# A change to a kernel

A Trainium2 kernel in raw Bass. Each change is traced through the code before it is run; then its result is given, and at the end why.

## The inputs

From the reference program:

~~~python
D_MODEL = 1024
BATCH = 1
SEQ = 256
DEPTH = 2
D_CONV = D_MODEL // 2
D_POOL = D_MODEL // 2
CONV_K = 31
POOL_WINDOWS = (2, 4, 8, 16)
N_POOL_GROUPS = len(POOL_WINDOWS)
POOL_GROUP = D_POOL // N_POOL_GROUPS
POOL_OUT_GROUP = D_MODEL // N_POOL_GROUPS
N_BRANCHES = 2
D_IN = 2 * D_CONV + D_POOL + N_BRANCHES * D_MODEL
N_EXPERT_GROUPS = 4
EXPERTS_PER_GROUP = 8
N_EXPERTS = N_EXPERT_GROUPS * EXPERTS_PER_GROUP
TOP_K = 2
D_EXPERT = D_MODEL // 4
N_MOD = 6
EPS = 1e-6
HEAD_DIM = 64
N_HEADS = D_MODEL // HEAD_DIM
SWA_Q_HEADS = N_HEADS // 2
SWA_KV_HEADS = max(1, SWA_Q_HEADS // 4)
MOBA_HEADS = N_HEADS - SWA_Q_HEADS
SWA_WIDTH = SWA_Q_HEADS * HEAD_DIM
SWA_KV_WIDTH = SWA_KV_HEADS * HEAD_DIM
MOBA_WIDTH = MOBA_HEADS * HEAD_DIM
MIX_WIDTH = SWA_WIDTH + MOBA_WIDTH
IN_COLS = SWA_WIDTH + 2 * SWA_KV_WIDTH + 3 * MOBA_WIDTH
SWA_WINDOW = 128
SWA_BLOCK = 128
MOBA_BLOCK = 256
MOBA_TOPK = 3
MOBA_Q_CHUNK = 128
T5_BUCKETS = 32
T5_MAX_DIST = 128
N_MOD_2 = 9
def setup_inputs(seed=0):
    out = dict(first_inputs(seed))
    for name, value in second_inputs(seed + 1).items():
        if name != "x":
            out[name + "_2"] = value
    return out
def setup_inputs(seed=0):
    import zlib
    import numpy as np
    out = dict(_drawn_inputs(seed))
    spreads = {}
    factors = {'conv_b': 4.547,
     'conv_ln_g': 3.743,
     'conv_ln_b': 7.085,
     'b_conv_out': 5.677,
     'b_router_group': 27.118,
     'b_router_expert': 6.597,
     'mix_b_in_2': 5.396,
     'attn_sinks_2': 4.4,
     'group_gain_2': 7.184,
     'ada_b_2': 2.836}
    for name, (base, spread) in spreads.items():
        noise = np.random.default_rng([zlib.crc32(name.encode()), seed]).standard_normal(out[name].shape)
        drawn = base * np.exp(spread * noise) if base else spread * noise
        out[name] = __import__('jax').numpy.asarray(drawn.astype(out[name].dtype))
    for name, factor in factors.items():
        out[name] = (out[name] * factor).astype(out[name].dtype)
    return out
~~~

## The kernel

This version passes the check below. Parts that the changes do not touch are left out, as marked.

~~~python
import itertools
import math
from contextlib import ExitStack
import numpy as np
import concourse.bass as bass
from concourse import mybir
F32 = mybir.dt.float32
F32R = mybir.dt.float32r
ALU = mybir.AluOpType
ACT = mybir.ActivationFunctionType
X = mybir.AxisListType.X
P = 128
T = 256
D = 1024
KD = D // P
# ... lines 16 to 28 left out
NE = GRP * EPG
NL = GRP + NE
HD = 64
NH = 16
SWA = 8
WIN = 128
BUCKETS = 32
MAX_DIST = 128
NEG = -1e30
UNITS_FF = 2816 // 256
RING = 4
BUF = 3 * KD * 256
COLS = 768
AC = COLS // P
ARENA = 10560
# ... lines 44 to 49 stand in the diff
EXPERT_1 = [16 + e for e in range(28)] + [45, 46, 48, 50]
AHEAD_1 = [44, 47, 49]
AHEAD_AT = {26: 0, 29: 1, 30: 2}
AHEAD_SUM = {28: 0, 30: 1, 31: 2}
UNITS_1 = 48
ADA_2 = [None] * AHEAD + [5 + 2 * i for i in range(9)]
FFN_2A = [3, 4] + [6 + 2 * i for i in range(9)]
MIX_2, OUT_2 = [23, 24, 25], [26, 27, 28]
AHEAD_2 = [29, 31, 32]
FFN_2B = [30] + [33 + e for e in range(10)]
UNITS_2 = 40
assert UNITS_1 % RING == 0 and UNITS_2 % RING == 0
PIECE = 1024
SPLITS = 3
PIECES_FF = 6 * UNITS_FF
# ... lines 65 to 80 left out
NAMES = ("vec_t vec ada_acc ada_sum ada_mod sq sum std rstd hn h proj ev v conv ln1 lnc lnq ln2 lnd lnr lnz lns "
         "upad pooled yb_t yb ya_t ya mix o_t xm log_t log ada_part lexp pad ht_t ht sel rank route gath_t gath "
# ... lines 83 to 86 left out
def build(nc, a, out, scratch):
    with ExitStack() as ctx:
# ... lines 89 to 92 left out
        ring = sb("ring", [P, RING, BUF])
# ... lines 94 to 102 left out
        bias = sb("bias", [P, NH, T])
        acc = sb("acc", [P, 2, COLS])
# ... lines 105 to 107 left out
        ones = sb("ones", [P, P])
# ... lines 109 to 114 left out
        cvec = sb("cvec", [P, 2 * KD])
# ... lines 116 to 122 left out
        before = sb("before", [P, P])
        ahead = sb("ahead", [P, AHEAD * AC])
# ... lines 125 to 129 left out
        ps = ctx.enter_context(nc.psum_tensor("ps", [P, 8, 512], F32))
# ... lines 131 to 188 left out
        first_in, consts, init_t, init_v, bias_w, bias_r, bias_m, out_s, out_e, fin = (
            sem(n) for n in "first_in consts init_t init_v bias_w bias_r bias_m out_s out_e fin".split())
        arrived, all_in, layer_go = sem("arrived"), sem("all_in"), sem("layer_go")
        cleared = [sem(n) for n in NAMES] + [sem(n) for n in ("act_own", "dve_own", "pool_own", "pe_own")]
        S = Named(**{n: s for n, s in zip(NAMES, cleared)})
# ... lines 194 to 208 left out
        def wait_landed(eng, blk, l, unit, extra=0, parts=(0, 1)):
            for part in parts:
                eng.wait_ge(landed[unit % RING][part], (turn(blk, l, unit) + extra + 1) * (32, 16)[part])
        def release(eng, unit, parts=(0, 1)):
            for part in parts:
                eng.sem_inc(free[unit % RING][part], 1)
        def units_in(u):
            return u - 1 if u >= AHEAD else 1
        def boundary(eng, own, n, clears=False):
            eng.drain().then_inc(arrived, 1)
            if clears:
                eng.wait_ge(arrived, (n + 1) * 4)
                eng.sem_inc(all_in, 1)
# ... lines 222 to 227 left out
        def w3(unit):
            return ring[:, unit % RING, :].rearrange("p (g k n) -> p g k n", g=3, k=KD)
        def wada(unit):
            return ring[:, unit % RING, :].rearrange("p (k n) -> p k n", k=KD)
        def wdown(unit):
            return ring[:, unit % RING, 2 * KD * 256:].rearrange("p (c n) -> p c n", c=2)
# ... lines 234 to 261 left out
        def _(sp):
            def acquire(blk, l, unit, extra=0, parts=(0, 1)):
                for part in parts:
                    sp.wait_ge(free[unit % RING][part], turn(blk, l, unit) + extra + 1)
            def send(unit, i, dst, src):
                sp.dma_start(dst, src).then_inc(landed[unit % RING][i // 2], 16)
# ... lines 268 to 270 left out
            def ada_columns(unit, w, l, cols):
                for i, (k0, k1) in enumerate(THIRDS):
                    send(unit, i, wada(unit)[:, k0:k1, :], kpn(w[bass.ds(l, 1)], cols, k0, k1))
            def ada_unit(blk, l, w, u, extra=0, col=None):
                unit = (ADA_1, ADA_2)[blk][u]
                acquire(blk, l, unit, extra)
                ada_columns(unit, w, l, slice(u * COLS, (u + 1) * COLS) if col is None else bass.ds(col, COLS))
            def ahead_unit(blk, l, u):
                unit = (AHEAD_1, AHEAD_2)[blk][u]
                cols = slice(u * COLS, (u + 1) * COLS)
                with sp.If(l < L - 1):
# ... lines 282 to 285 left out
                with sp.Else():
# ... lines 287 to 289 left out
                    else:
                        sp.sem_inc(landed[unit % RING][0], 32)
                        sp.sem_inc(landed[unit % RING][1], 16)
            def group_unit(blk, l, unit, w, groups):
                acquire(blk, l, unit)
                wl = w[bass.ds(l, 1)]
# ... lines 296 to 304 left out
            def expert_unit(blk, l, unit, e, extra=0):
                acquire(blk, l, unit, extra, (0,))
                n = KD * 256
                for g, w in enumerate((a.w_expert_gate, a.w_expert_up)):
                    send(unit, g, ring[:, unit % RING, g * n:(g + 1) * n], w[bass.ds(l, 1), bass.ds(e, 1)].rearrange(
                        "a b (p k) n -> p (a b k n)", k=KD))
                acquire(blk, l, unit, extra, (1,))
                send(unit, 2, ring[:, unit % RING, 2 * n:], a.w_expert_down[bass.ds(l, 1), bass.ds(e, 1)].rearrange(
                    "a b (p c) n -> p (a b c n)", c=2))
            def ffn_unit(l, f, unit, e, extra=0):
                acquire(1, l, unit, extra, (0,))
                for g, w in enumerate((a.ffn_w_gate_2, a.ffn_w_up_2)):
                    send(unit, g, w3(unit)[:, g], w[bass.ds(l, 1), f, :, bass.ds(e * 256, 256)].rearrange(
                        "a (k p) n -> p (a k) n", p=P))
                acquire(1, l, unit, extra, (1,))
                send(unit, 2, wdown(unit), a.ffn_w_down_2[bass.ds(l, 1), f, bass.ds(e * 256, 256), :].rearrange(
                    "a (k p) n -> p (a k) n", p=P))
            def rows_1(l):
                lc = bass.ds(l, 1)
                def rows(name, src):
                    at, n = ROWS_1[name]
                    sp.dma_start(stg[at:at + n, 0, :], src[lc, :].rearrange("a (k p) -> (a k) p", p=P)
                                 ).then_inc(rows_in, 16)
                rows("norm1", a.mixer_norm_g)
                rows("ada", a.b_ada)
                rows("conv_b", a.conv_b)
                rows("ln_g", a.conv_ln_g)
                rows("ln_b", a.conv_ln_b)
                rows("out_b", a.b_conv_out)
                rows("pool_s", a.pool_scale)
                rows("norm2", a.ffn_norm_g)
                sp.dma_start(stg[0:TAPS * KC, 1, :], a.conv_w[lc].rearrange("a j (c p) -> (a j c) p", p=P)
                             ).then_inc(rows_in, 16)
            def rows_2(l):
                lc = bass.ds(l, 1)
                def put(dst, src):
                    sp.dma_start(dst, src).then_inc(rows_in, 16)
# ... lines 342 to 352 left out
            def next_rows(blk, l):
                with sp.If(l < L - 1):
                    sp.wait_ge(rows_read, l + L * blk + 1)
                    (rows_1, rows_2)[blk](nc.s_assert_within(l + 1, 1, L - 1, skip_runtime_bounds_check_because=
                                                             "this way is taken only where l < L - 1"))
                if blk == 0:
                    with sp.Else():
                        sp.wait_ge(rows_read, L)
                        rows_2(0)
            xin = tA.rearrange("p k t -> p (k t)").rearrange("p (h d) -> p h d", h=TH)
            sp.dma_start(stg[0:8, 0, :], a.c[0].rearrange("(k p) -> k p", p=P)).then_inc(first_in, 16)
            sp.dma_start(stg[8:16, 0, :], a.c_2[0].rearrange("(k p) -> k p", p=P)).then_inc(first_in, 16)
            sp.dma_start(stg[16:24, 0, :], a.final_norm_g.rearrange("(k p) -> k p", p=P)).then_inc(first_in, 16)
            sp.dma_start(rt[0:BUCKETS, 0:NH], a.rel_bias_2).then_inc(first_in, 16)
            sp.dma_start(rt[0:BUCKETS, 16:16 + 384], a.bucket_onehot).then_inc(first_in, 16)
            sp.dma_start(gb.rearrange("p k t -> p (k t)")[0:NH, 0:384], a.mask).then_inc(first_in, 16)
            sp.dma_start(xin, a.x[0].rearrange("(h p) d -> p h d", p=P)).then_inc(first_in, 16)
# ... lines 370 to 382 stand in the diff
                lc = bass.ds(l, 1)
                sp.dma_start(wr[:, :, 0:GRP], a.w_router_group[lc].rearrange("a (k p) n -> p (a k) n", p=P)
                             ).then_inc(small[0], 16)
                sp.dma_start(wr[:, :, GRP:NL], a.w_router_expert[lc].rearrange("a (k p) n -> p (a k) n", p=P)
                             ).then_inc(small[0], 16)
                sp.dma_start(rb[:, 0:GRP], a.b_router_group[lc, :].to_broadcast([P, GRP])).then_inc(small[0], 16)
                sp.dma_start(rb[:, GRP:NL], a.b_router_expert[lc, :].to_broadcast([P, NE])).then_inc(small[0], 16)
                for u in range(1, 5):
                    group_unit(0, l, WIN_1[u], a.w_in, WIN_GROUPS[u])
                ada_unit(0, l, a.w_ada, 3)
                acquire(0, l, BRANCH_1)
                wo = ring[:, BRANCH_1 % RING, 0:4 * D].rearrange("p (k n) -> p k n", k=KC)
                for half in range(2):
                    cols = slice(half * 512, half * 512 + 512)
                    send(BRANCH_1, half, wo[:, :, cols], kpn(a.w_conv_out[lc], cols, 0, KC))
                send(BRANCH_1, 2, ring[:, BRANCH_1 % RING, 4 * D:5 * D].rearrange("p (g n) -> p g n", g=KC),
                     a.pool_w[lc].rearrange("a g p n -> p (a g) n"))
                for u in (4, 5):
                    ada_unit(0, l, a.w_ada, u)
                for j in range(2):
                    group_unit(0, l, OUT_1[j], a.w_out, [2 * j, 2 * j + 1])
                for u in (6, 7):
                    ada_unit(0, l, a.w_ada, u)
                with sp.Fori(0, NE // RING - 1) as i:
# ... lines 407 to 414 left out
            with sp.Fori(0, L) as l:
                ffn_unit(l, 0, FFN_2A[0], 0)
                ffn_unit(l, 0, FFN_2A[1], 1)
                sp.wait_ge(layer_go, l + L + 2)
                lc = bass.ds(l, 1)
                def put(dst, src):
                    sp.dma_start(dst, src).then_inc(small[1], 16)
# ... lines 422 to 427 left out
                with sp.Fori(0, 2) as i:
                    for j in range(4):
                        ada_unit(1, l, a.ada_w_2, 3 + j, i * 2, (i * 4 + 3 + j) * COLS)
                        ffn_unit(l, 0, FFN_2A[2 + j], i * 4 + 2 + j, i * 2)
                ada_unit(1, l, a.ada_w_2, 11)
# ... lines 433 to 440 left out
                for u in range(1, AHEAD):
                    ahead_unit(1, l, u)
                with sp.Fori(0, 2) as i:
# ... lines 444 to 449 left out
            sp.wait_ge(out_e, 4)
            otile = tA.rearrange("p k t -> p (k t)").rearrange("p (h d) -> p h d", h=TH)
            sp.dma_start(out[0].rearrange("(h p) d -> p h d", p=P), otile).then_inc(fin, 16)
            sp.wait_ge(fin, 16)
        @block.tensor
        def _(pe):
# ... lines 456 to 463 left out
            def sum_squares(n, parts=1, bank=2, order=range(KD)):
                for i, k in enumerate(order):
# ... lines 466 to 468 left out
                    last = mm(ps[:, bank, half * T:half * T + T], ones[:], tA[:, k, :],
                              start=(i % per == 0), stop=(i % per == per - 1))
                last.then_inc(S.sum, 1)
            def ada_sum(n, slot, bank, col=0):
                pe.wait_ge(S.ada_acc, n + 1)
                for c in range(AC):
                    last = mm(ps[:, bank, col + c:col + c + 1], acc[:, slot, c * P:(c + 1) * P], ones[:, 0:1],
                              start=True, stop=True)
                last.then_inc(S.ada_sum, 1)
            def vectors(n_a, n_b):
# ... lines 479 to 481 left out
                pe.sem_inc(rows_read, 1)
            def thrice(dst, slot, n, w, v_hi, v_lo, start, stop):
                hi, lo = (w(split_part(slot, part, n)) for part in range(2))
                mm(dst, hi, v_hi, start=start, stop=False, skip_group_check=True)
                mm(dst, hi, v_lo, start=False, stop=False, skip_group_check=True)
                return mm(dst, lo, v_hi, start=False, stop=stop, skip_group_check=True)
# ... lines 488 to 511 left out
            def free_after(s, count, unit):
                pe.wait_ge(s, count)
                release(pe, unit)
            def experts(l, nw):
# ... lines 516 to 596 left out
                for e in range(NE):
# ... lines 598 to 603 left out
                    if e == 1:
                        ada_sum(7 - AHEAD, (7 - AHEAD) % 2, 3)
                    if e in AHEAD_SUM:
                        u = AHEAD_SUM[e]
                        ada_sum(8 - AHEAD + u, (8 - AHEAD + u) % 2, 3, u * AC)
                    if e and e % EPG == 0:
                        scatter(e // EPG - 1)
                scatter(GRP - 1)
            for b in range(3):
                release(pe, b)
            pe.wait_ge(first_in, 16 * 7)
            pe.wait_ge(consts, 4)
            pe.transpose(ps[:, 4, 0:24], stg[0:24, 0, :], ident[0:24, 0:24]).then_inc(init_t, 1)
            mm(ps[0:NH, 5, 0:384], rt[0:BUCKETS, 0:NH], rt[0:BUCKETS, 16:400], start=True, stop=True
               ).then_inc(init_t, 1)
            for k in range(KD):
                for hf in range(TH):
                    at = k * T + hf * P
                    last = pe.transpose(ps[:, at // 512, at % 512:at % 512 + P],
                                        tA.rearrange("p k t -> p (k t)")[:, hf * D + k * P:hf * D + (k + 1) * P],
                                        ident[:])
            last.then_inc(init_t, 1)
            pe.wait_ge(init_v, 4)
            pe.wait_ge(bias_r, 32)
            for i in range(NH // 2):
                if i >= 4:
                    pe.wait_ge(bias_m, i - 3)
                mm(ps[:, 4 + i % 4, :], act[:].rearrange("p a b t -> p (a b t)")[:, 0:P],
# ... lines 632 to 639 stand in the diff
                pe.wait_ge(rows_in, (l + 1) * (16 * ROW_LOADS))
                vectors(NR_1, TAPS * KC)
                def ada_later(u):
                    pe.wait_ge(S.ada_mod, units_in(u - 1))
                    ada_sum(u - AHEAD, (u - AHEAD) % 2, 5)
                for i in range(14):
                    u, g = divmod(i, 3)
                    unit = WIN_1[u]
                    if g != 1:
                        wait_landed(pe, 0, l, unit, parts=(g // 2,))
                    if i == 13:
                        wait_landed(pe, 0, l, unit, parts=(1,))
                    if i == 4:
                        pe.wait_ge(S.v, 1)
# ... lines 654 to 670 left out
                    if g == 2 or i == 13:
                        pe.wait_ge(S.proj, i + 1)
                        release(pe, unit)
                    if i == 11:
                        for c in range(KC):
                            pe.wait_ge(S.conv, c + 1)
                            last = mm(ps[:, 6, 0:T], ones[:], cv[:, c, :], start=(c == 0), stop=(c == KC - 1))
                        last.then_inc(S.ln1, 1)
                    elif i == 12:
                        for c in range(KC):
                            pe.wait_ge(S.lnq, c + 1)
                            last = mm(ps[:, 7, 0:T], ones[:], sg[:, c, :], start=(c == 0), stop=(c == KC - 1))
# ... lines 683 to 686 left out
                pw = ring[:, BRANCH_1 % RING, 4 * D:5 * D].rearrange("p (g n) -> p g n", g=KC)
# ... lines 688 to 693 left out
                wo = ring[:, BRANCH_1 % RING, 0:4 * D].rearrange("p (k n) -> p k n", k=KC)
# ... lines 695 to 703 left out
                release(pe, BRANCH_1)
                ada_later(4)
                pe.wait_ge(S.mix, 4)
                for j in range(4):
# ... lines 708 to 714 left out
                    if j % 2:
                        pe.wait_ge(S.o_t, j + 1)
                        release(pe, unit)
# ... lines 718 to 740 left out
                mm(ps[:, 4, GRP:2 * GRP], ones[:], og[:, 0, :], start=False, stop=True)
                mm(ps[:, 4, 2 * GRP:3 * GRP], ones[:], og[:, 0, :], start=True, stop=False)
                mm(ps[:, 4, 2 * GRP:3 * GRP], ones[:], og[:, 1, :], start=False, stop=True).then_inc(S.rank, 1)
# ... lines 744 to 785 left out
            with pe.Fori(0, L) as l:
# ... lines 787 to 789 left out
                for f in range(2):
                    base, pb = UNITS_FF * f, PIECES_FF * f
                    if f:
                        ada_sum(9, 1, 3, 0)
# ... lines 794 to 803 left out
                    with pe.Fori(0, 2) as i:
                        for j in range(4):
# ... lines 806 to 808 left out
                            if f == 0:
                                pe.wait_ge(S.ada_mod, i * 4 + j + units_in(2))
                                ada_sum(i * 4 + j, j % 2, 3)
                    pe.wait_ge(S.prod, base + 10)
                    gate_up(58, pb + 58)
                    if f:
                        ada_sum(10, 0, 3, AC)
                        ada_sum(11, 1, 3, 2 * AC)
# ... lines 817 to 851 left out
                    release(pe, m0)
# ... lines 853 to 859 left out
                    release(pe, m1)
# ... lines 861 to 868 left out
                    release(pe, m2)
                    ada_sum(8, 0, 7)
# ... lines 871 to 879 left out
                    for i in range(NH + 3):
                        if i < NH:
# ... lines 882 to 887 left out
                        if 0 <= t < NH:
# ... lines 889 to 911 left out
                    for c in range(KD):
# ... lines 913 to 918 left out
                        if c in (3, 5, 7):
                            pe.wait_ge(S.mm, 9 + c + 1)
                            release(pe, unit)
# ... lines 922 to 930 left out
        def _(eng):
            own = Own(eng, act_own)
            act_ = nc.scalar.activation
            def square(k, src):
                act_(tA[:, k, :], src, ACT.Square).then_inc(S.sq, 1)
# ... lines 936 to 947 left out
            def root(n, width=D, bank=2, cols=T):
                eng.wait_ge(S.sum, n + 1)
                act_(std[:, 0:cols], ps[:, bank, 0:cols], ACT.Sqrt, bias=eps[:, 0:1], scale=1.0 / width
                     ).then_inc(S.std, 1)
            tables = itertools.count()
            def table(kind):
                n = next(tables) % 16
                act_(none[:, n:n + 1], eps[:], kind)
            def shift(p, at, mods, split=False, k0=0, k1=KD):
                if k0 == 0:
                    eng.wait_ge(S.ada_mod, units_in(mods - 1))
                for k in range(k0, k1):
                    eng.wait_ge(S.hn, KD * p + k + 1)
                    act_(hsp[:, 0, k, :] if split else h[:, k, :], h[:, k, :], ACT.Identity,
                         bias=mod[:, at + k:at + k + 1]).then_inc(S.h, 1)
            def xk(k):
                return x[:, k, :]
            def high(at, count, l, unit, n, extra=0):
# ... lines 966 to 969 left out
                act_(split_part(at % SPLITS, 0, n), piece(unit, n), ACT.Identity).then_inc(S.whi, 1)
            def gate_silu(slot, count):
                eng.wait_ge(S.wused, count)
                act_(silu[:, slot, :, :], ps[:, 0:2, 0:T], ACT.Silu).then_inc(S.sil, 1)
            def high_act(slot, count, pieces=None):
# ... lines 975 to 977 left out
                act_(asp[:, slot, 0], silu[:, slot, :, :], ACT.Identity).then_inc(S.ph, 1)
            def gather(nw):
                for w in range(nw):
                    eng.wait_ge(S.gt_t, w + 1)
                    for j in range(2):
                        act_(gselT[:, w, 2 * j:2 * j + 2, :], ps[:, 6 + j, :].rearrange("p (g t) -> p g t", g=2),
                             ACT.Identity).then_inc(S.gt, 1)
                    for k in range(KD):
                        eng.wait_ge(S.gath_t, w * KD + k + 1)
                        act_(hsg[:, 0, k, :] if nw == 1 else hg[:, w, k, :], ps[:, k % 4, :], ACT.Identity
                             ).then_inc(S.gath, 1)
            def experts(l, nw):
                def silu_slots(e):
                    eng.wait_ge(S.wused, up_piece(e, 3) + 1)
                    if nw == 1:
                        act_(silu_1[:, e % 2, :], ps[:, e % 2, 0:256], ACT.Silu).then_inc(S.sil, 1)
                        return
                    for w in range(nw):
                        last = act_(silu[:, e % 2, w, :], ps[:, w, 0:256], ACT.Silu)
                    last.then_inc(S.sil, 1)
                def high_parts(n0, n1):
                    for n in range(n0, min(n1, PIECES_1) if nw == 1 else n0):
# ... lines 1000 to 1004 left out
                        act_(high_piece(n % HIGHS, j), piece(EXPERT_1[e], j), ACT.Identity).then_inc(S.whi, 1)
                def results(e):
                    eng.wait_ge(S.wused, down_piece(e, 1) + 1)
                    for w in range(nw):
                        last = act_(yg[:, w, :].rearrange("p (n m) -> p n m", n=2), ps[:, 4 + 2 * w:6 + 2 * w, :],
                                    ACT.Identity)
                    last.then_inc(S.yg, 1)
                high_parts(0, up_piece(0, 3) + HIGHS)
                for e in range(NE):
                    done = up_piece(e, 3) + HIGHS
                    silu_slots(e)
                    high_parts(done, done + 2)
                    if e and e % EPG == 0:
                        results(e - 1)
                    high_parts(done + 2, up_piece(e + 1, 1) + HIGHS)
                    eng.wait_ge(S.at_t, e + 1)
                    if nw == 1:
                        act_(act_r[:, e % 2, 0, :], ps[:, 2, 0:2 * P], ACT.Identity).then_inc(S.at, 1)
                    else:
                        act_(actT[:, e % 2, 0:nw], ps[:, 2, 0:nw * 256].rearrange("p (w c n) -> p w c n", w=nw, c=2),
                             ACT.Identity).then_inc(S.at, 1)
                    high_parts(max(done + 2, up_piece(e + 1, 1) + HIGHS), up_piece(e + 1, 3) + HIGHS)
                results(NE - 1)
            eng.wait_ge(init_t, 1)
            act_(cvec[:], ps[:, 4, 0:16], ACT.Silu).then_inc(init_v, 1)
            eng.wait_ge(init_v, 1)
# ... lines 1031 to 1036 stand in the diff
                squares(xk)
                root(0, bank=6)
                table(ACT.Sigmoid)
                shift(0, 0, 3)
                for pair in range(2):
                    eng.wait_ge(S.proj, 2 + 2 * pair)
                    act_(sg[:, 2 * pair:2 * pair + 2, :], ps[:, 1 + 2 * pair, :].rearrange("p (c t) -> p c t", c=2),
                         ACT.Sigmoid).then_inc(S.ev, 1)
                for pair in range(2):
                    eng.wait_ge(S.proj, 5 + pair)
                    eng.wait_ge(S.upad, 1)
                    act_(upad[:, 2 * pair:2 * pair + 2, UPAD:], ps[:, pair, :].rearrange("p (c t) -> p c t", c=2),
                         ACT.Identity).then_inc(S.ev, 1)
                for i in range(6, 14):
                    eng.wait_ge(S.proj, i + 1)
                    gate, j = (ga, i - 6) if i < 10 else (gb, i - 10)
                    act_(gate[:, 2 * j:2 * j + 2, :], ps[:, i % 4, :].rearrange("p (c t) -> p c t", c=2),
                         ACT.Sigmoid).then_inc(S.ev, 1)
                    if i == 11:
                        for c in range(KC):
                            eng.wait_ge(S.lnc, c + 1)
                            act_(sg[:, c, :], cv[:, c, :], ACT.Square).then_inc(S.lnq, 1)
                        table(ACT.Sqrt)
                    elif i == 12:
                        eng.wait_ge(S.ln2, 1)
                        act_(std[:, 0:T], ps[:, 7, 0:T], ACT.Sqrt, bias=eps[:, 0:1], scale=1.0 / DC
# ... lines 1063 to 1065 left out
                for c in range(KC):
                    eng.wait_ge(S.lnz, c + 1)
                    act_(cv[:, c, :], cv[:, c, :], ACT.Silu, bias=row(vA, ROWS_1, "ln_b", c),
# ... lines 1069 to 1074 left out
                for j in range(4):
                    eng.wait_ge(S.ht_t, j + 1)
                    act_(tA.rearrange("p k t -> p (k t)")[:, j * 512:(j + 1) * 512], ps[:, j, :], ACT.Identity
                         ).then_inc(S.ht, 1)
                eng.wait_ge(S.log, 1)
                act_(rt[:, 80:88], rt[:, 72:80], ACT.Exp).then_inc(S.lexp, 1)
                eng.wait_ge(S.log, 2)
                act_(rt[:, 90:92], rt[:, 88:90], ACT.Exp).then_inc(S.lexp, 1)
# ... lines 1083 to 1099 left out
            with eng.Fori(0, L) as l:
# ... lines 1101 to 1103 left out
                for f in range(2):
# ... lines 1105 to 1166 left out
                    for n, (dst, c0, bank, name) in enumerate(tiles):
                        eng.wait_ge(S.mm, n + 1)
                        cs = range(1 if name == "k" else 2)
                        for c in cs:
                            last = act_(dst[:, c0 + c, :], ps[:, bank, c * T:(c + 1) * T], ACT.Identity,
                                        bias=row(vB, ROWS_3, name, c0 + c))
                        last.then_inc(S.qk, 1)
                    eng.wait_ge(small[1], (l + 1) * (16 * SMALL_2))
                    for i in range(NH + 3):
                        if i < NH:
                            st = stat[:, i % 4, :]
                            eng.wait_ge(S.nm, i + 1)
                            act_(pr[:, i % 4, 0:T], sc[:, i % 4, 0:T], ACT.Exp, bias=st[:, 2:3], accum_out=st[:, 4:5])
                            last = act_(pr[:, i % 4, T:384], sc[:, i % 4, T:384], ACT.Exp, bias=st[:, 3:4],
                                        accum_out=st[:, 5:6])
                            if i < SWA:
                                own(last)
                                last = act_(st[:, 6:8], st[:, 2:4], ACT.Exp, bias=sinks[:, i:i + 1])
                            last.then_inc(S.e, 1)
                        if i == NH:
                            table(ACT.Sqrt)
                        t = i - 2
                        if 0 <= t < NH:
# ... lines 1190 to 1192 left out
                            act_(pt[:, t % 2, :], ps[:, 6 + t % 2, 0:384], ACT.Identity).then_inc(S.pt, 1)
                        t = i - 3
                        if t >= 0 and t % 2:
                            eng.wait_ge(S.pv, t + 1)
                            act_(yT[:, t // 2, :], ps[:, t // 2 % 2, 0:T], ACT.Identity).then_inc(S.y, 1)
# ... lines 1198 to 1205 left out
            for j in range(4):
                eng.wait_ge(out_s, j + 1)
                act_(tA.rearrange("p k t -> p (k t)")[:, j * 512:(j + 1) * 512], ps[:, j, :], ACT.Identity
                     ).then_inc(out_e, 1)
        @block.vector
        def _(eng):
            v_ = nc.vector
            own = Own(eng, dve_own)
            def ada_unit(blk, l, unit, n, slot, cond, extra=0, k0=0, k1=KD):
                w = wada(unit)
                if k0 == 0:
                    wait_landed(eng, blk, l, unit, extra)
                    if isinstance(n, int) and n >= 2:
                        eng.wait_ge(S.ada_sum, n - 1)
                for k in range(k0, k1):
                    if k == 0:
                        last = v_.tensor_scalar(acc[:, slot, :], w[:, 0, :], cond[:, 0:1], None, ALU.mult)
                    else:
                        eng.wait_ge(S.ada_part, n * (KD - 1) + k)
                        last = v_.scalar_tensor_tensor(acc[:, slot, :], w[:, k, :], cond[:, k:k + 1],
                                                       acc[:, slot, :], ALU.mult, ALU.add)
                    last.then_inc(S.ada_part if k < KD - 1 else S.ada_acc, 1)
                if k1 == KD:
                    eng.wait_ge(S.ada_acc, n + 1)
                    release(eng, unit)
            def ada_mod(u, bias_at, bank):
                eng.wait_ge(S.ada_sum, u - AHEAD + 1)
                v_.tensor_tensor(mod[:, bass.ds(u * AC, AC)], ps[:, bank, 0:AC], vA[:, bass.ds(u * AC + bias_at, AC)],
                                 ALU.add).then_inc(S.ada_mod, 1)
            def mod_ahead(bias_at):
                n = AHEAD * AC
                v_.tensor_tensor(mod[:, 0:n], ahead[:], vA[:, bias_at:bias_at + n], ALU.add).then_inc(S.ada_mod, 1)
            def keep_ahead(n, bank):
                eng.wait_ge(S.ada_sum, n)
                v_.tensor_copy(ahead[:], ps[:, bank, 0:AHEAD * AC]).then_inc(S.ada_mod, 1)
# ... lines 1241 to 1243 left out
            def gains(scale_at, gain):
                own(v_.scalar_tensor_tensor(gs[:], mod[:, scale_at:scale_at + KD], 1.0, gain, ALU.add, ALU.mult))
            def normalize(n, k0=0, k1=KD):
# ... lines 1247 to 1249 left out
                for k in range(k0, k1):
                    v_.scalar_tensor_tensor(h[:, k, :], x[:, k, :], gs[:, k:k + 1], rstd[:, 0:T], ALU.mult, ALU.mult
                                            ).then_inc(S.hn, 1)
            def low(at, count, unit, n):
# ... lines 1254 to 1256 left out
                if n in (3, 5):
                    eng.wait_ge(S.wlo, count + 1)
                    release(eng, unit, (n // 4,))
            def product(slot, count):
                eng.wait_ge(S.sil, count)
                v_.tensor_tensor(silu[:, slot, :, :], silu[:, slot, :, :], ps[:, 0:2, T:2 * T], ALU.mult
# ... lines 1263 to 1265 left out
                v_.tensor_tensor(asp[:, slot, 1], silu[:, slot, :, :], asp[:, slot, 0].bitcast(F32), ALU.subtract
                                 ).then_inc(S.act, 1)
            def low_tokens(p, at, n, k0, k1):
                for k in range(k0, k1):
                    eng.wait_ge(S.h, KD * n + k + 1)
                    v_.scalar_tensor_tensor(hsp[:, 1, k, :], h[:, k, :], mod[:, at + k:at + k + 1],
                                            hsp[:, 0, k, :].bitcast(F32), ALU.add, ALU.subtract
                                            ).then_inc(S.hl, 1)
            def copy_vectors(n_a, n_b):
                eng.wait_ge(S.vec_t, 1)
                own(v_.tensor_copy(vA[:, 0:n_a], ps[:, 4, 0:n_a]))
                own(v_.tensor_copy(vB[:, 0:n_b], ps[:, 4, 128:128 + n_b]))
                own.wait()
            v_.memset(ones[:], 1.0).then_inc(consts, 1)
            v_.memset(eps[:], EPS).then_inc(consts, 1)
# ... lines 1281 to 1301 stand in the diff
                def ada1(u):
                    ada_unit(0, l, ADA_1[u], u - AHEAD, (u - AHEAD) % 2, cvec)
                def mod1(u):
                    ada_mod(u, ROWS_1["ada"][0], 5)
                v_.memset(vpad[:, :, 0:PAD], 0.0)
                with eng.If(l < L - 1):
                    v_.tensor_copy(cnext[:], cvec[:, 0:KD])
                with eng.Else():
                    v_.tensor_copy(cnext[:], cvec[:, KD:2 * KD])
                copy_vectors(NR_1, TAPS * KC)
                mod_ahead(ROWS_1["ada"][0])
                eng.wait_ge(S.ada_mod, units_in(2))
                gains(8, row(vA, ROWS_1, "norm1", 0, KD))
                invert(0)
                normalize(0)
                def glu(pair):
                    eng.wait_ge(S.ev, 1 + pair)
                    v_.tensor_tensor(vpad[:, 2 * pair:2 * pair + 2, PAD:], sg[:, 2 * pair:2 * pair + 2, :],
                                     ps[:, 2 * pair, :].rearrange("p (c t) -> p c t", c=2), ALU.mult
                                     ).then_inc(S.v, 1)
                    eng.wait_ge(S.v, pair + 1)
                def conv(c):
                    own(v_.tensor_scalar(cv[:, c, :], vpad[:, c, 0:T], vB[:, c:c + 1],
                                         row(vA, ROWS_1, "conv_b", c), ALU.mult, ALU.add))
                    for j in range(1, TAPS):
                        own.wait()
                        last = v_.scalar_tensor_tensor(cv[:, c, :], vpad[:, c, j:j + T],
                                                       vB[:, j * KC + c:j * KC + c + 1], cv[:, c, :],
                                                       ALU.mult, ALU.add)
# ... lines 1331 to 1339 left out
                for c in range(KC):
                    v_.scalar_tensor_tensor(cv[:, c, :], ps[:, 6, 0:T], -1.0 / DC, cv[:, c, :], ALU.mult, ALU.add
# ... lines 1342 to 1345 left out
                for c in range(KC):
                    v_.tensor_tensor(cv[:, c, :], cv[:, c, :], rstd[:, 0:T], ALU.mult).then_inc(S.lnz, 1)
                mod1(3)
                for j in range(KD):
                    eng.wait_ge(S.yb_t, j // 2 + 1)
                    v_.scalar_tensor_tensor(gb[:, j, :], ps[:, j // 2, j % 2 * T:j % 2 * T + T],
                                            row(vA, ROWS_1, "pool_s", j), gb[:, j, :], ALU.mult, ALU.mult
                                            ).then_inc(S.yb, 1)
                ada1(4)
                for j in range(KD):
                    eng.wait_ge(S.ya_t, j // 2 + 1)
                    v_.scalar_tensor_tensor(ga[:, j, :], ps[:, j // 2, j % 2 * T:j % 2 * T + T],
                                            row(vA, ROWS_1, "out_b", j), ga[:, j, :], ALU.add, ALU.mult
# ... lines 1359 to 1362 left out
                for j in range(KD):
                    eng.wait_ge(S.o_t, j // 2 + 1)
                    v_.scalar_tensor_tensor(x[:, j, :], ps[:, j // 2, j % 2 * T:j % 2 * T + T],
                                            mod[:, 16 + j:17 + j], x[:, j, :], ALU.mult, ALU.add
# ... lines 1367 to 1393 left out
                def first_of(dst, values, top, c, tmp, n):
                    own.link(v_.tensor_tensor(tmp, values, wide(top, n), ALU.is_equal))
                    for hf in range(TH):
                        own(v_.scalar_tensor_tensor(tmp[:, hf, :], tmp[:, hf, :], -64.0, iota[:, 0:n],
                                                    ALU.mult, ALU.add))
# ... lines 1399 to 1405 left out
                for hf in range(TH):
                    own(v_.tensor_tensor(lg[:, hf, :], ps[:, 4, hf * NL:(hf + 1) * NL], rb[:], ALU.add))
# ... lines 1408 to 1412 left out
                eng.sem_inc(S.sel, 1)
                for hf in range(TH):
                    for g in range(GRP):
                        own(v_.tensor_scalar(sel[:, hf, g, :], lg[:, hf, GRP + g * EPG:GRP + (g + 1) * EPG],
                                             og[:, hf, g:g + 1], None, ALU.mult))
                eng.wait_ge(S.rank, 1)
                own(v_.tensor_reduce(rt[:, 296:297], ps[:, 4, 2 * GRP:3 * GRP], X, ALU.max))
                own.link(v_.tensor_tensor(rank, ps[:, 4, 0:2 * GRP].rearrange("p (h n) -> p h n", h=TH), og, ALU.mult))
                own(v_.tensor_copy(most[0:1, 0:1], rt[0:1, 296:297]))
                own.link(v_.tensor_reduce(r1, rank, X, ALU.add))
                own.link(v_.tensor_tensor(rank, og, iota[:, 0:GRP].unsqueeze(1).to_broadcast([P, TH, GRP]), ALU.mult))
                own.link(v_.tensor_reduce(r2, rank, X, ALU.add))
                own.link(v_.scalar_tensor_tensor(r2, r2, float(P), r1, ALU.mult, ALU.add))
                for w in range(WINDOWS_MAX):
                    own.link(v_.tensor_scalar(slot[:, w, :], r1, float(P), -8192.0 if w == 0 else 8192.0,
                                              ALU.is_ge, ALU.mult))
                    own.link(v_.scalar_tensor_tensor(slot[:, w, :], r2, -float(P) * w - (8192.0 if w else 0.0),
                                                     slot[:, w, :], ALU.add, ALU.add))
# ... lines 1431 to 1434 left out
                own.link(v_.tensor_reduce(tin, sel.rearrange("p h g e -> p h e g"), X, ALU.add))
                own.link(v_.tensor_reduce(m1, tin, X, ALU.max))
                first_of(o1, tin, m1, c1, cand, EPG)
                own.link(v_.scalar_tensor_tensor(tin, o1, -3e38, tin, ALU.mult, ALU.add))
# ... lines 1439 to 1442 left out
                own.link(v_.tensor_reduce(gsum, eg.rearrange("p (h n) -> p h n", h=TH), X, ALU.add))
                own.link(v_.scalar_tensor_tensor(wa, e2, 1.0, gsum, ALU.add, ALU.mult))
                own.link(v_.reciprocal(wa, wa))
                own.link(v_.tensor_tensor(wb, wa, e2, ALU.mult))
                for hf in range(TH):
                    own.link(v_.tensor_scalar(cm8[:, hf, :], o1[:, hf, :], wa[:, hf:hf + 1], None, ALU.mult))
                    last = v_.scalar_tensor_tensor(cm8[:, hf, :], o2[:, hf, :], wb[:, hf:hf + 1], cm8[:, hf, :],
                                                   ALU.mult, ALU.add)
# ... lines 1451 to 1453 left out
                def experts(nw):
# ... lines 1455 to 1471 left out
                    def weigh(e):
# ... lines 1473 to 1475 left out
                        for w in range(nw):
                            to = act_1[:, e % 2, :] if nw == 1 else act[:, e % 2, w, :]
                            gate = silu_1[:, e % 2, :] if nw == 1 else silu[:, e % 2, w, :]
                            last = v_.scalar_tensor_tensor(to, gate, cslot[:, w, e:e + 1],
                                                           ps[:, e % 2 if nw == 1 else w, 256:512],
                                                           ALU.mult, ALU.mult)
# ... lines 1482 to 1486 left out
                    def add_group(g):
                        for p in range(4):
# ... lines 1489 to 1492 left out
                            for c in range(2):
                                k = 2 * p + c
                                last = v_.scalar_tensor_tensor(x[:, k, :], ps[:, bank, c * T:(c + 1) * T],
                                                               mod[:, 40 + k:41 + k], x[:, k, :],
                                                               ALU.mult, ALU.add)
# ... lines 1498 to 1503 left out
                    for e in range(NE):
# ... lines 1505 to 1515 left out
                        if e == 0:
                            def ada(k0, k1):
                                ada_unit(0, l, ADA_1[7], 7 - AHEAD, (7 - AHEAD) % 2, cvec, 0, k0, k1)
# ... lines 1519 to 1521 left out
                        elif e in AHEAD_AT:
                            def ada(k0, k1, u=AHEAD_AT[e], n=8 - AHEAD + AHEAD_AT[e]):
                                ada_unit(0, l, AHEAD_1[u], n, n % 2, cnext, 0, k0, k1)
# ... lines 1525 to 1538 left out
            for k in range(KD):
                v_.scalar_tensor_tensor(x[:, k, :], x[:, k, :], fvec[:, k:k + 1], rstd[:, 0:T], ALU.mult, ALU.mult)
            boundary(eng, own, L + 1, clears=True)
            with eng.Fori(0, L) as l:
                def mod2(n):
                    ada_mod(n, 0, 3)
                def post(n, j, factor, gate_at, ready=None):
                    own.link(v_.scalar_tensor_tensor(gs[:], mod[:, gate_at:gate_at + KD], factor,
                                                     vA[:, 96 + 8 * j:104 + 8 * j], ALU.mult, ALU.mult))
                    invert(n)
                    eng.wait_ge(S.rstd, n + 1)
                    for k in range(KD):
                        v_.scalar_tensor_tensor(h[:, k, :], ps[:, 4 + k // 2, k % 2 * T:k % 2 * T + T],
                                                gs[:, k:k + 1], rstd[:, 0:T], ALU.mult, ALU.mult
                                                ).then_inc(S.post, 1)
                    for k in range(POOL_ADDS, KD):
                        eng.wait_ge(S.post, KD * j + k + 1)
                        v_.tensor_tensor(x[:, k, :], x[:, k, :], h[:, k, :], ALU.add).then_inc(S.xd, 1)
                c2 = cvec[:, KD:2 * KD]
                copy_vectors(NR_2, NR_3)
                mod_ahead(0)
                for f in range(2):
# ... lines 1561 to 1563 left out
                    def ada_now(k0, k1, j=0, i=None):
                        if f == 0:
                            n, extra = (j, 0) if i is None else (i * 4 + j, i * 2)
                            ada_unit(1, l, ADA_2[AHEAD + j], n, j % 2, c2, extra, k0, k1)
                    def ada_next(u, k0, k1):
                        if f:
                            ada_unit(1, l, AHEAD_2[u], 9 + u, (9 + u) % 2, cnext, 0, k0, k1)
# ... lines 1571 to 1607 left out
                    with eng.Fori(0, 2) as i:
                        for j in range(4):
# ... lines 1610 to 1620 left out
                            if f == 0:
                                mod2(i * 4 + AHEAD + j)
# ... lines 1623 to 1631 left out
                    else:
                        ada_unit(1, l, ADA_2[11], 8, 0, c2, 0, 0, 5)
# ... lines 1634 to 1639 left out
                    ada_unit(1, l, ADA_2[11], 8, 0, c2, 0, 5, KD)
                    eng.wait_ge(small[1], (l + 1) * (16 * SMALL_2))
                    eng.wait_ge(S.qk, 3)
                    for hf in range(TH):
                        last = v_.tensor_tensor(va[:, hf, :], ps[:, 2, T + hf * P:T + (hf + 1) * P], vbias[:, 0:P],
                                                ALU.add)
                    last.then_inc(S.vv, 1)
                    for hf in range(TH):
                        eng.wait_ge(S.mm, 8 + hf)
                        v_.tensor_tensor(vb[:, hf, :], ps[:, 3 * (1 - hf), :], vbias[:, P:], ALU.add
                                         ).then_inc(S.vv, 1)
                    ada_mod(11, 0, 7)
                    for i in range(NH + 1):
                        if i < NH:
# ... lines 1654 to 1656 left out
                            own(v_.scalar_tensor_tensor(sc[:, i % 4, 0:T], bank[:, 0:T], HD ** -0.5, bias[:, i, :],
                                                        ALU.mult, ALU.add))
                            v_.scalar_tensor_tensor(sc[:, i % 4, T:384], bank[:, T:384], HD ** -0.5,
                                                    bias[:, i, P:T], ALU.mult, ALU.add).then_inc(S.sc, 1)
# ... lines 1661 to 1663 left out
                            if i < SWA:
                                last = v_.tensor_scalar(st[:, 2:4], st[:, 0:2], sinks[:, i:i + 1], -1.0,
                                                        ALU.max, ALU.mult)
                            else:
                                last = v_.tensor_scalar(st[:, 2:4], st[:, 0:2], -1.0, None, ALU.mult)
                            last.then_inc(S.nm, 1)
                        t = i - 1
                        if t >= 0:
                            st = stat[:, t % 4, :]
                            eng.wait_ge(S.e, t + 1)
                            if t < SWA:
                                own.link(v_.tensor_tensor(st[:, 4:6], st[:, 4:6], st[:, 6:8], ALU.add))
                            own.link(v_.reciprocal(st[:, 4:6], st[:, 4:6]))
                            v_.tensor_scalar(pr[:, t % 4, 0:T], pr[:, t % 4, 0:T], st[:, 4:5], None, ALU.mult)
                            v_.tensor_scalar(pr[:, t % 4, T:384], pr[:, t % 4, T:384], st[:, 5:6], None, ALU.mult
# ... lines 1679 to 1689 left out
        def _(eng):
# ... lines 1691 to 1709 left out
            with eng.Fori(0, L) as l:
# ... lines 1711 to 1730 left out
                for j in range(4):
                    eng.wait_ge(S.ya, 2 * j + 2)
                    g_.tensor_tensor(ga[:, 2 * j:2 * j + 2, :], ga[:, 2 * j:2 * j + 2, :], gb[:, 2 * j:2 * j + 2, :],
                                     ALU.add).then_inc(S.mix, 1)
# ... lines 1735 to 1744 left out
            with eng.Fori(0, L) as l:
                for n in range(3):
                    for k in range(POOL_ADDS):
                        eng.wait_ge(S.post, KD * n + k + 1)
                        g_.tensor_tensor(x[:, k, :], x[:, k, :], h[:, k, :], ALU.add).then_inc(S.xp, 1)
# ... lines 1750 to 1766 left out
def kernel(**inputs):
# ... lines 1768 to 1778 left out
    scratch = nc.dram_tensor("bias_rows", (NH, 384), F32, kind="Internal").ap()
# ... lines 1780 to 1782 left out
~~~

## The check

Each version is built for the chip and then run in the instruction-level simulator with its race detector on. The run must end, and the outputs must be finite and agree with the reference within bounds. A version can fail by a data race, a semaphore race, a deadlock, NaN or inf, wrong values, a read of memory that it has not written, or a refusal by the build. The simulator fills memory that was never written with NaN and refuses most reads of bytes that still belong to an earlier tile.

## Change 1, to the kernel above

~~~diff
--- before.py
+++ after.py
@@ -44,6 +44,7 @@
 WINDOWS_MAX = T // P
 SLOTS = GRP * P
 AHEAD = 3
+FIRST_DVE = 4
 WIN_1 = [3, 4, 5, 6, 7]
 ADA_1 = [None] * AHEAD + [8, 10, 11, 14, 15]
 BRANCH_1, OUT_1 = 9, [12, 13]
@@ -370,13 +371,8 @@
             for u in range(AHEAD):
                 acquire(0, 0, u)
                 ada_columns(u, a.w_ada, 0, slice(u * COLS, (u + 1) * COLS))
-                if u == 0:
-                    sp.wait_ge(init_t, 1)
-                    rows_1(0)
-                    sp.wait_ge(bias_r, 16)
-                    toeplitz = bass.AP(scratch.tensor, 0, [[1, P], [384, NH], [1, T]])
-                    sp.dma_start(ring[:, 3, 0:NH * T].rearrange("p (h t) -> p h t", h=NH), toeplitz
-                                 ).then_inc(bias_r, 16)
+            sp.wait_ge(init_t, 1)
+            rows_1(0)
             with sp.Fori(0, L) as l:
                 group_unit(0, l, WIN_1[0], a.w_in, WIN_GROUPS[0])
                 sp.wait_ge(layer_go, l + 1)
@@ -632,8 +628,21 @@
                    ring[:, 3, i * 512:(i + 1) * 512], start=True, stop=True).then_inc(init_t, 1)
             pe.wait_ge(init_t, 3 + NH // 2)
             release(pe, 3)
-            for u in range(AHEAD):
+            for u in range(AHEAD - 1):
                 ada_sum(u, u % 2, 0, u * AC)
+            u = AHEAD - 1
+            wait_landed(pe, 0, 0, u)
+            for k in range(FIRST_DVE, KD):
+                for c in range(AC):
+                    mm(ps[:, 0, u * AC + c:u * AC + c + 1], wada(u)[:, k, c * P:(c + 1) * P], cvec[:, k:k + 1],
+                       start=(k == FIRST_DVE and c == 0), stop=False, skip_group_check=True)
+            pe.wait_ge(S.ada_acc, u + 1)
+            for c in range(AC):
+                last = mm(ps[:, 0, u * AC + c:u * AC + c + 1], acc[:, u % 2, c * P:(c + 1) * P], ones[:, 0:1],
+                          start=False, stop=True, skip_group_check=True)
+            last.then_inc(S.ada_sum, 1)
+            pe.wait_ge(S.ada_sum, u + 1)
+            release(pe, u)
             boundary(pe, own, 0)
             with pe.Fori(0, L) as l:
                 sum_squares(0, bank=6)
@@ -1031,6 +1040,18 @@
             act_(fvec[:], ps[:, 4, 16:24], ACT.Identity).then_inc(init_v, 1)
             eng.wait_ge(bias_w, 1)
             eng.dma_start(scratch, ga.rearrange("p k t -> p (k t)")[0:NH, 0:384]).then_inc(bias_r, 16)
+            eng.wait_ge(bias_r, 16)
+            toeplitz = bass.AP(scratch.tensor, 0, [[1, P], [384, NH], [1, T]])
+            eng.dma_start(ring[:, 3, 0:NH * T].rearrange("p (h t) -> p h t", h=NH), toeplitz).then_inc(bias_r, 16)
+            eng.wait_ge(init_t, 3)
+            xf = x[:].rearrange("p k t -> p (k t)")
+            for j in range(4):
+                last = act_(xf[:, j * 512:(j + 1) * 512], ps[:, j, :], ACT.Identity)
+            last.then_inc(init_v, 1)
+            for i in range(NH // 2):
+                eng.wait_ge(init_t, 4 + i)
+                act_(bias[:, 2 * i:2 * i + 2, :], ps[:, 4 + i % 4, :].rearrange("p (c t) -> p c t", c=2), ACT.Identity
+                     ).then_inc(bias_m, 1)
             boundary(eng, own, 0)
             with eng.Fori(0, L) as l:
                 table(ACT.Sqrt)
@@ -1281,21 +1302,20 @@
             eng.wait_ge(init_t, 2)
             v_.tensor_tensor(ga.rearrange("p k t -> p (k t)")[0:NH, 0:384], ps[0:NH, 5, 0:384],
                              gb.rearrange("p k t -> p (k t)")[0:NH, 0:384], ALU.add).then_inc(bias_w, 1)
-            eng.wait_ge(init_t, 3)
-            xf = x[:].rearrange("p k t -> p (k t)")
-            eng.wait_ge(init_v, 2)
-            for j in range(4):
-                last = v_.tensor_copy(xf[:, j * 512:(j + 1) * 512], ps[:, j, :])
-            last.then_inc(init_v, 1)
             eng.wait_ge(bias_w, 1)
             eng.sem_inc(init_v, 1)
-            ada_unit(0, 0, 0, 0, 0, cvec)
-            for i in range(NH // 2):
-                eng.wait_ge(init_t, 4 + i)
-                v_.tensor_copy(bias[:, 2 * i:2 * i + 2, :], ps[:, 4 + i % 4, :].rearrange("p (c t) -> p c t", c=2)
-                               ).then_inc(bias_m, 1)
-            for u in range(1, AHEAD):
+            eng.wait_ge(init_v, 2)
+            for u in range(AHEAD - 1):
                 ada_unit(0, 0, u, u, u % 2, cvec)
+            u = AHEAD - 1
+            wait_landed(eng, 0, 0, u)
+            eng.wait_ge(S.ada_sum, u - 1)
+            v_.tensor_scalar(acc[:, u % 2, :], wada(u)[:, 0, :], cvec[:, 0:1], None, ALU.mult).then_inc(S.ada_part, 1)
+            for k in range(1, FIRST_DVE):
+                eng.wait_ge(S.ada_part, u * (KD - 1) + k)
+                last = v_.scalar_tensor_tensor(acc[:, u % 2, :], wada(u)[:, k, :], cvec[:, k:k + 1], acc[:, u % 2, :],
+                                               ALU.mult, ALU.add)
+                last.then_inc(S.ada_part if k < FIRST_DVE - 1 else S.ada_acc, 1)
             keep_ahead(AHEAD, 0)
             boundary(eng, own, 0, clears=True)
             with eng.Fori(0, L) as l:
~~~

### Trace

1. Hunks in order.
 - Constant `FIRST_DVE = 4`.
 - SP: the toeplitz load into ring slot 3 leaves the `u == 0` branch. `rows_1(0)` (`stg`, `rows_in`) now follows all three ada loads.
 - PE: units 0 and 1 keep `ada_sum`. Unit 2 becomes matmuls on `wada(2)` and `cvec` for k=4..7 plus a sum of `acc` slot 0, in bank 0 columns 12..17. It uses `landed[2]`, `S.ada_acc`, `S.ada_sum` and `free[2]`.
 - ACT: gains the toeplitz DMA (`bias_r`), the x copy from banks 0-3 (`init_v`) and the bias copies from banks 4-7 (`bias_m`).
 - DVE: loses both copies. It increments `init_v` before `wait_ge(init_v, 2)`, and runs unit 2 for k=0..3 only.

2. Is the toeplitz DMA ordered behind its source? ACT waits `bias_w` 1, issues the scratch store (+16), waits `bias_r` 16, then loads. The Trainium skill's DMA page says landed data is known only at the full completion count, and that count is waited for. PE still waits `bias_r` 32 before reading ring slot 3. SP's first user of slot 3 is unit 3, whose acquire needs `release(pe, 3)`, given after `init_t` reaches 11. No earlier writer of slot 3 is printed. This is ordered.

3. `rows_1(0)` overwrites `stg[0:24, 0]`. `init_t` 1 comes from the PE transpose that reads it, and the wait moved with the rows. The units ahead of it need only `release(pe, b)`, which PE gives before any wait. No cycle arises.

4. Bank traffic. The x transposes fill 2048 columns, banks 0-3, and end in `init_t` 3. ACT waits for 3 and copies four times 512 columns, then increments `init_v`. PE's next write to bank 0 is `ada_sum(0)`, after `init_v` 4. Do four increments need that copy? They are cvec, fvec, x copy and the DVE `sem_inc`: exactly four, so all are required. Bank 5 is read by the DVE add, whose `bias_w` is waited for before its `sem_inc`. Bank 4 is read by cvec and fvec. PE's bias matmuls into 4-7 are therefore safe.

5. Bias loop. i=0: PE writes bank 4 and makes `init_t` 4; ACT waits 4 and makes `bias_m` 1. i=4: PE waits `bias_m` 1 before rewriting bank 4. i=7: PE waits 4, ACT waits 11. ACT reaches the loop after `init_v` is complete on its side, so PE's wait for 4 can be met. No deadlock. ACT may read PSUM, and its outputs go to SBUF.

6. DVE unit 2. Acc slot 0 was read by PE for unit 0; `wait_ge(S.ada_sum, 1)` covers the reuse. `ada_part` stands at 14 after two units; k=0 makes 15. k=1 waits 15 and makes 16, k=2 waits 16 and makes 17, k=3 waits 17 and makes `ada_acc` 3. The total is 17, not 21, yet the boundary clears the semaphores named in `NAMES`, and the layer loop starts at n=0. The count closes.

7. PE unit 2. `wait_landed` on slot 2 precedes the reads. cvec is complete by `init_v` 4. The first matmul, k=4 c=0, has `start=True`. By the Trainium skill's PSUM page it clears the bits of the whole bank in the written quadrants but leaves data, so columns 0..11 keep units 0 and 1. c=1..5 find clear bits and overwrite; k=5..7 accumulate; the `ones` matmul adds the k=0..3 partial. Each column receives the sum over p and k, eight k in all. Operands are SBUF, K=M=128, N=1. The values are right.

8. Slot 2's release. PE waits `S.ada_sum` 3 and then releases both parts. That follows `ada_acc` 3, after DVE's last read of the slot. DVE no longer releases, so there is still one release. `keep_ahead` waits for 3 before reading bank 0.

9. Waits removed with the moved block: `init_t` 3 (moved to ACT) and `init_v` 2, which formerly stood ahead of both DVE increments of `init_v`. Now DVE runs:
 `eng.wait_ge(bias_w, 1)`, `eng.sem_inc(init_v, 1)`, `eng.wait_ge(init_v, 2)`.
 The increment depends on `init_t` 2 and DVE's own add. Does anything place it after ACT's cvec activation? ACT starts cvec at `init_t` 1; PE goes on to `init_t` 2 without waiting for ACT; DVE follows PE. No printed edge runs from ACT to that increment.

10. Who waits on low values of `init_v`? ACT has `act_(cvec...).then_inc(init_v, 1)` followed by `eng.wait_ge(init_v, 1)`. In the old order only cvec's completion could supply the first 1, since DVE could not increment below 2. Now either cvec's completion or DVE's `sem_inc` can supply it. ACT's wait can pass while the Silu, with a possible table load, is in flight. That is a wait which two unordered increments can meet.

11. Does DVE's wait for 2 lose cvec? Its own 1 is already in; the second must come from ACT, whose queue is strict FIFO with cvec first. So cvec is ready for `ada_unit(0)`, while fvec may not be. `fvec` is used only beyond boundaries. ACT's early pass leads only to the fvec activation, which does not read cvec. Data therefore stay correct. The flaw is in the semaphore, not the values.

12. Comparison with `arrived`: several engines increment it, but the printed wait asks for all four of a round, so no subset can satisfy it. PE's `init_v` 4 is of that kind. ACT's wait for 1 and DVE's wait for 2 ask for a subset of increments from two engines.

13. Weighing. Values, banks, ring slots and progress all close. The one fault found is `init_v`: DVE's increment is unordered with ACT's `wait_ge(init_v, 1)`, and it exists in the program's ordering whatever the timing. A checker of semaphore order should report it in the prologue, before any output. The doubt is whether the checker reports such a wait when no data depend on it. The forecast is a semaphore race.

Verdict before the run: it fails with a semaphore race (chance of passing: 36 in 100).

### Result

The version failed with a semaphore race.

~~~text
SemaphoreRace: DVE (I-9653) increments semaphore 123:init_v from 2 to 3 and is not ordered after Activation (I-7797)'s wait for it >= 1, which can be met by Activation (I-7795) (incremented it to 1) and also by this update: on hardware the wait may pass after either.
~~~

## Trying a fix

Step 10, resting on step 9, found it: I-7797 is Activation's wait for `init_v` 1, I-7795 the cvec activation that met it, and I-9653 the DVE `sem_inc` from 2 to 3. DVE's wait for 2 must again precede its increment.

~~~diff
--- before.py
+++ after.py
@@ -1304,6 +1304,6 @@
                              gb.rearrange("p k t -> p (k t)")[0:NH, 0:384], ALU.add).then_inc(bias_w, 1)
             eng.wait_ge(bias_w, 1)
+            eng.wait_ge(init_v, 2)
             eng.sem_inc(init_v, 1)
-            eng.wait_ge(init_v, 2)
             for u in range(AHEAD - 1):
                 ada_unit(0, 0, u, u, u % 2, cvec)
~~~

DVE's increment now follows the fvec increment, which follows Activation's wait for 1. The x copy's increment follows both counted ones on the same engine, so DVE's wait for 2 is safe. Activation reaches fvec without needing the `sem_inc`, so no cycle arises, and PE's wait still collects four. The remaining risk is a fault hidden behind the first, perhaps in PE's partial accumulation into bank 0 or the moved release. Chance of passing: 86 in 100.

The patched version passed the check.

The run confirms in the simulator, and not on a chip, that the order closes the fault. "must again precede" is too strong: by the code a DVE wait for 1 before `sem_inc`, in place of the wait for 2, would order the increment after cvec's; no run tried that. The patch gives up starting `ada_unit(0, ...)` before fvec is done. PE's wait for 4 needs fvec anyway.

## Why change 1 failed

For a wait for at least a count, an increment that it did not count must be ordered after the wait or after the increments that it counted; the message applies this. Before change 1, DVE's wait for 2 gave that order.

In the printed code a chip would lose no data: ACT's next activation reads PSUM, not `cvec`; `cvec` is first in ACT's FIFO; PE's 4 needs all. No chip was run.

The trace in hindsight. The forecast was right. Steps 9 and 10 decided it, and they hold. The result settles the doubt in step 13: the checker reports such a wait even where no printed data depend on it. The patched version leaves the unit 2 split and the copies moved to ACT untouched and passes, which agrees with steps 2 to 8 in the simulator. Step 12 also names DVE's wait for 2, which the message does not report: DVE's own increment was already in, so the one still needed was `cvec`'s, and `fvec`'s increment was ordered after `cvec`'s on the same engine. In the patched version DVE increments only after that wait, and ACT alone can supply the 2.

To carry over. When a wait moves below an increment of the same semaphore, list every wait on that semaphore that asks for fewer than all of its increments, by other engines and by the same one, and check that each increment it does not count is ordered after it or after those it counts, even where the data would stay right.
